# A change to a kernel

A Trainium2 kernel in raw Bass. Each change is traced through the code before it is run; then its result is given, and at the end why.

## The inputs

From the reference program:

~~~python
D_MODEL = 1024
BATCH = 1
SEQ = 512
DEPTH = 2
DEC_BATCH = 8
DEC_SEQ = 1
PAST_LEN = 1024
PAGE_SIZE = 128
F32 = jnp.float32
HEAD_DIM = 64
POOL_WINDOWS = (2, 4, 8, 16)
POOL_GROUPS = len(POOL_WINDOWS)
POOL_DIM = D_MODEL // 4
POOL_GROUP = POOL_DIM // POOL_GROUPS
POOL_BUF = max(POOL_WINDOWS) - 1
NSA_DIM = D_MODEL - POOL_DIM
NSA_HEADS = NSA_DIM // HEAD_DIM
NSA_KV_HEADS = 4
NSA_REP = NSA_HEADS // NSA_KV_HEADS
KV_DIM = NSA_KV_HEADS * HEAD_DIM
CMP_LEN = 32
CMP_STRIDE = 16
SLC_LEN = 64
SLC_TOP = 16
WINDOW = 512
QBLOCK = 128
IN_DIM_EVEN = POOL_DIM + NSA_DIM + 6 * KV_DIM + 3 * NSA_HEADS
RWKV_HEAD = 64
RWKV_HEADS = D_MODEL // RWKV_HEAD
DECAY_LORA = 64
AAA_LORA = 64
MV_LORA = 32
GATE_LORA = 128
LN_X_EPS = 64e-5
D_FF = 4 * D_MODEL
PLE_DIM = 256
RMS_EPS = 1e-6
N_EVEN = (DEPTH + 1) // 2
N_ODD = DEPTH // 2
NEG_INF = -1e30
SEL_BIG = 1e9
kernel_name = 'pool_nsa_rwkv7_hybrid_step'
~~~

The reference program's inputs, by name, type and shape:

~~~text
x_prompt: float32 [1, 512, 1024]
x_sample: float32 [8, 1, 1024]
cache_k: float32 [1, 80, 128, 2, 4, 64]
cache_v: float32 [1, 80, 128, 2, 4, 64]
page_table: int32 [8, 8]
state_win_k: float32 [1, 8, 512, 4, 64]
state_win_v: float32 [1, 8, 512, 4, 64]
state_pool: float32 [1, 8, 15, 256]
state_shift: float32 [1, 8, 1024]
state_wkv: float32 [1, 8, 16, 64, 64]
p_prompt: float32 [2, 1, 512, 256]
p_sample: float32 [2, 8, 1, 256]
norm_mix: float32 [2, 1024]
norm_mlp: float32 [2, 1024]
norm_ple: float32 [2, 1024]
mlp_w1: float32 [2, 1024, 4096]
mlp_w2: float32 [2, 4096, 1024]
ple_proj: float32 [2, 256, 1024]
ple_gate: float32 [2, 1024, 1024]
even_w_in: float32 [1, 1024, 2596]
even_w_out: float32 [1, 1024, 1024]
pool_w: float32 [1, 4, 64, 64]
pool_scale: float32 [1, 256]
q_gain: float32 [1, 64]
k_gain: float32 [1, 3, 64]
cmp_pe: float32 [1, 2, 32, 64]
cmp_w: float32 [1, 2, 32, 64, 64]
rwkv_mu: float32 [1, 6, 1024]
rwkv_wr: float32 [1, 1024, 1024]
rwkv_wk: float32 [1, 1024, 1024]
rwkv_wv: float32 [1, 1024, 1024]
rwkv_wo: float32 [1, 1024, 1024]
rwkv_w0: float32 [1, 1024]
rwkv_w1: float32 [1, 1024, 64]
rwkv_w2: float32 [1, 64, 1024]
rwkv_a0: float32 [1, 1024]
rwkv_a1: float32 [1, 1024, 64]
rwkv_a2: float32 [1, 64, 1024]
rwkv_v0: float32 [0, 1024]
rwkv_v1: float32 [0, 1024, 32]
rwkv_v2: float32 [0, 32, 1024]
rwkv_g1: float32 [1, 1024, 128]
rwkv_g2: float32 [1, 128, 1024]
rwkv_kk: float32 [1, 1024]
rwkv_ka: float32 [1, 1024]
rwkv_rk: float32 [1, 16, 64]
rwkv_lnw: float32 [1, 1024]
rwkv_lnb: float32 [1, 1024]
~~~

## The kernel

This version passes the check below. Parts that the changes do not touch are left out, as marked.

~~~python
import math
from contextlib import ExitStack
import numpy as np
import concourse.bass as bass
from concourse import mybir
F32 = mybir.dt.float32
F32R = mybir.dt.float32r
I32 = mybir.dt.int32
ALU = mybir.AluOpType
ACT = mybir.ActivationFunctionType
AX = mybir.AxisListType
D, SEQ, NS, PAST, PAGE = 1024, 512, 8, 1024, 128
T = SEQ + NS
HT = T // 2
KC = D // 128
HD, HEADS, GROUPS, REP = 64, 12, 4, 3
# ... lines 17 to 23 left out
RING = 4
# ... lines 25 to 27 left out
CH = 64
NCH = SEQ // CH
# ... lines 30 to 39 left out
U_R = U_T0 + TAIL
U_WO = U_R + 12
# ... lines 42 to 67 left out
    heads = np.array([(2 * gp + g2) * REP + r for gp in range(2) for r in range(REP) for g2 in range(2)])
# ... lines 69 to 96 left out
    lv = []
# ... lines 98 to 100 left out
    lv = np.stack(lv, 1).astype(np.float32)
# ... lines 102 to 110 left out
def build(nc, a, o):
    with ExitStack() as top:
        sb = lambda ctx, name, shape, dt=F32: ctx.enter_context(nc.sbuf_tensor(name, shape, dt))
        layer0_sems = []
        in_layer0 = []
        def sem(name):
            if not in_layer0:
                return top.enter_context(nc.semaphore(name))
            layer0_sems.append(nc.alloc_semaphore(name=name))
            return layer0_sems[-1]
        P = top.enter_context(nc.psum_tensor("P", [128, 8, 512], F32))
# ... lines 122 to 124 left out
        ident = sb(top, "ident", [128, 128])
        ones = sb(top, "ones", [128, 128])
        headones = sb(top, "headones", [128, 128])
        rstd = sb(top, "rstd", [128, T])
        full = sb(top, "full", [128, KC, T])
# ... lines 130 to 132 left out
        stores = sem("stores")
# ... lines 134 to 153 left out
        dve_step = sem("dve_step")
        act_step = sem("act_step")
        state = {"split": 0, "unit": 0, "tile": 0, "norm": 0, "stage": 0, "stores": 0, "half": 0, "early": 0,
                 "late": 0, "hid": 0, "sig": 0, "part": 0}
        used_up = {}
        class Chain:
            def __init__(self, eng, s, key):
                self.eng, self.sem, self.key = eng, s, key
                state.setdefault(key, 0)
            def __call__(self, ins):
                state[self.key] += 1
                ins.then_inc(self.sem, 1)
                self.eng.wait_ge(self.sem, state[self.key])
# ... lines 167 to 171 left out
        def stream_weights(sp, upto, between=None):
            upto = min(upto, NU)
            for u in range(state["unit"], upto):
                if between:
                    between(u)
                if u >= RING:
                    sp.wait_ge(wsplit_ready, u - RING + 1)
                sp.dma_start(ring[:, u % RING, :], a["weights"][stored_at(u)]).then_inc(weight_in[u % RING], 16)
            state["unit"] = max(upto, state["unit"])
# ... lines 181 to 301 left out
        def norm_dve(dve, step, i, dst, col, halves_of=None, n=0):
# ... lines 303 to 343 left out
            dve.reciprocal(rstd[:, :], rstd[:, :]).then_inc(rvar_ready, 1)
# ... lines 345 to 351 stand in the diff
                u = [sb(ctx, f"u{n}{layer}", [128, KC, T], F32R) for n in "hl"]
                hid = [sb(ctx, f"hid{n}{layer}", [128, HC, T], F32R) for n in "hl"]
# ... lines 354 to 357 left out
                block = ctx.enter_context(nc.Block(no_gpsimd_drain=True))
# ... lines 359 to 386 left out
                x_hid = [take_splits(HC) for _ in range(2)]
# ... lines 388 to 393 stand in the diff
                def _(sp):
# ... lines 395 to 401 left out
                    sp.dma_start(pl, a["p"][layer]).then_inc(stage_in, 16)
# ... lines 403 to 408 stand in the diff
                    weight_rests(pool, units[1:], ws)
                @block.tensor
                def _(pe):
# ... lines 412 to 421 left out
                                  t_gate + 3: lambda: pe.wait_ge(var_taken, at2 + 1)})
# ... lines 423 to 428 stand in the diff
                        split_head(act, full[:, k, :], xs[0][:, k, :])
                    weight_head(act, out[1], units, ws)
                    act.wait_ge(xsplit_ready, x_0 + KC)
                    for m in range(KC):
                        late_act(act, at1, m, t_out + m, c_1, u[0])
                        if m % 2:
# ... lines 435 to 442 stand in the diff
                            act.wait_ge(hid_squared, hid0 + HC * b + m + 1)
# ... lines 444 to 450 stand in the diff
                                late_act(act, at2, m, t_down + m, c_2, u[0])
# ... lines 452 to 462 left out
                def _(dve):
                    step = Chain(dve, dve_step, "dve")
                    def add_product_tile(t, m):
                        dve.wait_ge(tile_done, t + m + 1)
                        hv = halves(h[:, m, :])
                        dve.tensor_tensor(hv, hv, tile(t + m), ALU.add).then_inc(tile_free, 1)
                    def add_and_prepare(t, at, x0, col):
                        for m in range(KC):
                            add_product_tile(t, m)
# ... lines 472 to 477 stand in the diff
                        split_rest(dve, x_0 + k, full[:, k, :], xs[0][:, k, :], xs[1][:, k, :])
# ... lines 479 to 482 left out
                    for b, (up, t, down, t_down) in enumerate(halves_):
                        for m in range(HC + 1):
                            if m < HC:
                                dve.wait_ge(tile_done, t + m + 1)
                                if m >= 2 or b:
                                    dve.wait_ge(hid_squared, hid0 + HC * b + m - 1)
# ... lines 489 to 491 left out
# ... lines 492 to 500 stand in the diff
# ... lines 501 to 514 left out
        def layer0():
            with ExitStack() as c0:
# ... lines 517 to 563 left out
                with ExitStack() as c1:
# ... lines 565 to 576 left out
                    SS = spare[:, 0:NCOL]
# ... lines 578 to 616 left out
                    def _(pool):
                        weight_rests(pool, units, ws)
                        pool.wait_ge(xn_ready, (e + 1) * KC)
                        pool.memset(zr[:, :], 0.0).then_inc(zr_cleared, 1)
                    @block.sync
                    def _(sp):
                        stream_weights(sp, U_IN + 6)
                        sp.dma_start(pe_[:, :, :], a["cmp_pe"]).then_inc(cmp_in, 16)
                        for g2 in range(2):
                            r = slice(64 * g2, 64 * g2 + 64)
                            sp.dma_start(cw[r, :, :, :], a["cmp_w"][r, :, :, r]).then_inc(cmp_in, 16)
                        stream_weights(sp, U_OUT)
                        sp.wait_ge(wsplit_ready, U_IN + 7)
                        for dst, src in ((wgl, "wgl"), (to_rows, "to_rows"), (from_rows, "from_rows_wide")):
                            sp.dma_start(dst, a[src]).then_inc(stage_in, 16)
# ... lines 632 to 780 left out
                    def _(act):
                        for b in range(2):
                            for gp in range(2):
                                act.wait_ge(turned, 2 * b + gp + 1)
                                act.activation(Vt[:, b, :, gp * 128:(gp + 1) * 128],
                                               P[:, 2 * b + gp, :].rearrange("p (t d) -> p t d", t=NQ),
                                               ACT.Copy).then_inc(vcopied, 1)
                        act.wait_ge(turned, 5)
                        act.activation(Vn[:, :, :], P[0:NS, 4, :].rearrange("p (b d) -> p b d", b=2),
                                       ACT.Copy).then_inc(vcopied, 1)
# ... lines 791 to 1217 left out
        def attention(mix, Z, gates, Vt, Vn, VCt, VCp, PcT, KB, pages, bias, dist, samegs, blockno, own_head, SS,
                      s_done, prompt_scores_of_pair):
            with ExitStack() as ctx:
                SB, LAG = 6, 4
# ... lines 1222 to 1247 left out
                with nc.Block(no_gpsimd_drain=True) as block:
# ... lines 1249 to 1402 left out
                    def _(pool):
                        for w in range(NP):
                            pool.wait_ge(f_ready, w + 1)
                            n = width(w)
                            for b in range(2):
                                for g2 in range(2 - b):
                                    j = 2 * g2 + b
                                    x = S[:, w % SB, j, 0:n]
                                    mm = pool.tensor_scalar(x, x, st[:, w % SB, 4 + j:5 + j], None, ALU.mult)
                                mm.then_inc(pr_ready, 1)
                    @block.vector
                    def _(dve):
# ... lines 1415 to 1478 left out
                        add = lambda c, n, ps: step(dve.tensor_tensor(SS[:, c:c + n], ps, bias[:, c:c + n], ALU.add))
# ... lines 1480 to 1514 left out
                        dve.sem_inc(osb_ready, 1)
                        copy_out(NP // NQ - 1)
# ... lines 1517 to 1523 stand in the diff
                    K, V, L, N_ = (sb(c1, n, [128, KC, T]) for n in ("K", "V", "L", "N_"))
                    tg = sb(c1, "tg", [128, T])
                    twa = sb(c1, "twa", [128, T])
# ... lines 1527 to 1529 left out
                    mix_and_project(R, K, V, L, N_, twa, tg, wa2, inv, kk_root)
# ... lines 1531 to 1541 stand in the diff
                                 "Y": sb(c2, "Y", [128, 5, 2, 4, CH]),
# ... lines 1543 to 1550 stand in the diff
                xm = [sb(ctx, "xm" + n, [128, KC, T], F32R) for n in "hl"]
# ... lines 1552 to 1557 left out
                SQ, N_ = xn, xx
# ... lines 1559 to 1585 left out
                    def _(sp):
                        for dst, src in ((low[0][:, :, 0:64], a["rwkv_w1"]), (low[0][:, :, 64:128], a["rwkv_a1"]),
                                         (low[0][:, :, 128:256], a["rwkv_g1"]), (prev[:, :, :], a["state_shift"]),
                                         (to_rows[:, :, :], a["to_rows"][:, 0:KC, :]),
                                         (wa2[0:64, :], a["rwkv_w2"]), (wa2[64:128, :], a["rwkv_a2"])):
                            sp.dma_start(dst, src).then_inc(stage_in, 16)
                        sp.wait_ge(xn_ready, (e + 1) * KC)
                        sp.dma_start(o["shift"], xn[:, :, SEQ - 1:T]).then_inc(stores, 16)
                        stream_weights(sp, U_WO + 1)
                    @block.gpsimd
                    def _(pool):
                        weight_rests(pool, units, ws)
# ... lines 1598 to 1639 left out
                        def heads(j):
                            src = PROJ[j][2]
                            for k in range(KC):
                                act.wait_ge(mixed, j * KC + k + 1)
                                if j and k < KC - 1:
                                    act.wait_ge(chunk_used, (KC - 1) * (j - 1) + k + 1)
                                elif j:
                                    act.wait_ge(tile_done, firsts[j - 1] + KC)
                                split_head(act, src[:, k, :], xm[0][:, k, :])
# ... lines 1649 to 1753 left out
                    def _(sp):
                        sp.dma_start(from_rows[:, :, :], a["from_rows"]).then_inc(rows_in_, 16)
                        sp.dma_start(start["restart"][:, :, :], a["restart"]).then_inc(stage_in, 16)
                        sp.dma_start(start["ident2"][:, :], a["ident2"]).then_inc(stage_in, 16)
                    @block.gpsimd
                    def _(pool):
                        pool.memset(start["S"][:, :, :], 0.0).then_inc(start["s_ready"], 1)
                        pool.memset(start["Y"][:, :, :, :, :], 0.0).then_inc(start["y_zero"], 1)
                        for m in range(KC):
                            pool.wait_ge(kb_read, m + 1)
                            pool.wait_ge(s_made, m + 1)
                            pool.tensor_tensor(A[:, m, :], A[:, m, :], N_[:, m, :], ALU.mult).then_inc(kka_ready, 1)
                        pool.wait_ge(kka_ready, KC)
# ... lines 1767 to 1839 left out
        def decays(dve, step, c, L, start):
# ... lines 1841 to 1843 left out
# ... lines 1844 to 1850 stand in the diff
                ident2, E, Y, S = (start[n] for n in ("ident2", "E", "Y", "S"))
# ... lines 1852 to 1866 left out
                X = rstd[:, 0:512].rearrange("p (n t) -> p n t", n=KC)
# ... lines 1868 to 1879 left out
                half_rows = [(p, slice(64 * p, 64 * p + 64)) for p in range(2)]
                blocks = lambda x, lv, odd: x.rearrange("p (m two w) -> p m two w", two=2, w=1 << lv)[:, :, odd, :]
# ... lines 1882 to 1887 stand in the diff
                        for dst, src in ((tri, "tri"), (level, "level")):
                            sp.dma_start(dst, a[src]).then_inc(stage_in, 16)
                        for c in range(NCH):
                            sp.wait_ge(til_ready, c + 1)
# ... lines 1892 to 1897 stand in the diff
                    G_BANK = (2, 3, 6, 7)
                    @block.tensor
                    def _(pe):
                        def scores(c, q):
                            pe.wait_ge(til_ready, c + 1)
# ... lines 1903 to 1947 left out
                        def x_part(c):
# ... lines 1949 to 1953 left out
                            for n in range(KC):
                                at = slice(n * CH, (n + 1) * CH)
# ... lines 1956 to 1970 left out
                        def o_part(c, hf):
                            pe.wait_ge(sa_ready, c + 1)
                            for n in range(4 * hf, 4 * hf + 4):
                                at = slice(n * CH, (n + 1) * CH)
# ... lines 1975 to 1984 left out
                        def s_part(c):
                            for n in range(KC):
                                at = slice(n * CH, (n + 1) * CH)
                                for p, r in half_rows:
                                    pe.matmul(P[r, 5, at], tm[r, c % 2, 1, n, :], SA[r, n, :], start=True, stop=False)
                                for p, r in half_rows:
# ... lines 1991 to 1996 stand in the diff
                            turn(0, j)
                        for c in range(NCH + 1):
                            before, after = c > 0, c + 1 < NCH
                            for lv in range(LEV + 1):
                                if c < NCH:
# ... lines 2002 to 2009 stand in the diff
# ... lines 2010 to 2020 left out
# ... lines 2021 to 2026 stand in the diff
                            for p, r in half_rows:
# ... lines 2028 to 2031 left out
                    def _(act):
                        by_n = lambda bank: P[:, bank, :].rearrange("p (n t) -> p n t", n=KC)
# ... lines 2034 to 2044 left out
                        def y_copy(c, lv):
                            for hf in range(2):
                                act.wait_ge(y_done, tu_no(c, lv, hf))
                                act.activation(blocks(Y[:, lv - 1, hf, :, :].rearrange("p n t -> p (n t)"), lv, 0),
                                               compact(P[:, hf, 0:128], lv), ACT.Copy).then_inc(y_ready, 1)
                        def xc(c):
                            act.wait_ge(x_done, c + 1)
                            act.activation(X[:, :, :], by_n(4), ACT.Copy).then_inc(x_ready, 1)
                        def sac(c):
                            act.wait_ge(sa_done, c + 1)
                            act.activation(SA[:, :, :], by_n(5), ACT.Copy).then_inc(sa_ready, 1)
# ... lines 2056 to 2061 stand in the diff
                        copies(0)
                        for c in range(NCH + 1):
                            for lv in range(LEV + 1):
                                if lv == 1:
                                    act.wait_ge(y_zero, 1)
                                if c < NCH and lv:
# ... lines 2068 to 2073 stand in the diff
                                exps(c + 2)
# ... lines 2075 to 2080 stand in the diff
                            t = slice(c * CH, (c + 1) * CH)
                            pool.tensor_tensor(R[:, :, t], R[:, :, t], K[:, :, t], ALU.mult).then_inc(start["rk_ready"], 1)
# ... lines 2083 to 2092 left out
                                pool.wait_ge(sa_done, c)
# ... lines 2094 to 2104 stand in the diff
                        def tilde_sources(c):
# ... lines 2106 to 2145 left out
                        def tu(c, lv):
                            w = 1 << lv
                            for hf in range(2):
# ... lines 2149 to 2155 left out
                                else:
                                    dve.tensor_tensor(Uf[:, 4 * hf:4 * hf + 4, 32:64], Um(hf)[:, :, 32:64],
                                                      P[:, hf, 256:384].rearrange("p (n t) -> p n t", n=4),
                                                      ALU.add).then_inc(tu_ready, 1)
                        def new_state(c):
                            dve.wait_ge(s_done, c + 1)
                            dve.wait_ge(o_done, c + 1)
                            step(dve.tensor_tensor(S[:, :, :], S[:, :, :],
                                                   P[:, 5, :].rearrange("p (n t) -> p n t", n=KC), ALU.add))
# ... lines 2165 to 2170 stand in the diff
                        dve.wait_ge(stage_in, landed)
                        for q in range(4):
                            mask(0, q)
                        for c in range(NCH + 1):
                            before, after = c > 0, c + 1 < NCH
                            for lv in range(LEV + 1):
                                if c < NCH:
                                    tu(c, lv) if lv else tu_first(c)
                                if after and lv == 1:
# ... lines 2180 to 2185 stand in the diff
                                    mask(c + 1, 2 * (lv - 3))
# ... lines 2187 to 2260 stand in the diff
                pick = sb(ctx, "pick", [128, 128])
# ... lines 2262 to 2279 left out
                spread_read = sem("n_spread_read")
# ... lines 2281 to 2291 left out
                with nc.Block(no_gpsimd_drain=True) as block:
                    @block.sync
# ... lines 2294 to 2299 stand in the diff
                        pool.tensor_tensor(R[:, :, SEQ:T], R[:, :, SEQ:T], K[:, :, SEQ:T], ALU.mult).then_inc(rk_ready, 1)
                        pool.tensor_tensor(head_rk[:, :, :], headones[:, :].unsqueeze(1).to_broadcast([128, KC, 128]),
                                           vec[:, V_RK:V_RK + KC].unsqueeze(2).to_broadcast([128, KC, 128]),
                                           ALU.mult).then_inc(head_rk_ready, 1)
# ... lines 2304 to 2402 left out
        with nc.Block(no_gpsimd_drain=True) as block:
            @block.sync
            def _(sp):
                sp.dma_start(h[:, :, :], a["x"]).then_inc(fixed_in, 16)
                sp.dma_start(vec[:, :], a["vec"]).then_inc(fixed_in, 16)
                sp.dma_start(ones[:, :], a["ones"]).then_inc(fixed_in, 16)
                sp.dma_start(ident[:, :], a["ident"]).then_inc(fixed_in, 16)
                sp.dma_start(headones[:, :], a["headones"]).then_inc(fixed_in, 16)
                stream_weights(sp, RING)
                sp.wait_ge(fixed_in, 80)
        in_layer0.append(True)
        layer0()
# ... lines 2415 to 2422 stand in the diff
                sp.dma_start(o["y"], h[:, :, :]).then_inc(stores, 16)
                state["stores"] += 16
                sp.wait_ge(stores, state["stores"])
def kernel(**inputs):
# ... lines 2427 to 2451 left out
    two = lambda v: np.concatenate([v, v])[:, None]
# ... lines 2453 to 2500 left out
    rows = lambda v: v.transpose(2, 1, 0).reshape(v.shape[2], -1)
# ... lines 2502 to 2504 left out
    pr, sa = slice(0, SEQ), slice(SEQ, T)
# ... lines 2506 to 2519 left out
~~~

## The check

Each version is built for the chip and then run in the instruction-level simulator with its race detector on. The run must end, and the outputs must be finite and agree with the reference within bounds. A version can fail by a data race, a semaphore race, a deadlock, NaN or inf, wrong values, a read of memory that it has not written, or a refusal by the build. The simulator fills memory that was never written with NaN and refuses most reads of bytes that still belong to an earlier tile.

## Change 1, to the kernel above

~~~diff
--- before.py
+++ after.py
@@ -345,7 +345,7 @@
         def late_root(act, i):
             act.wait_ge(rvar_ready, i + 1)
             act.activation(rstd[:, :], rstd[:, :], ACT.Sqrt).then_inc(rstd_ready, 1)
-        def tail(layer, u0):
+        def tail(layer, u0, sample=None):
             HC = FF // 128 // 2
             with ExitStack() as ctx:
                 ws = sb(ctx, f"ws_t{layer}", [128, 2, 2, UW], F32R)
@@ -388,6 +388,16 @@
                 x_2 = take_splits(KC)
                 x_pl = take_splits(2)
                 c_1, c_2 = V_MLP + KC * layer, V_PLE + KC * layer
+                if sample:
+                    STEPS = 5
+                    state_row = lambda s: full[:, 2 + s % 2, 0:KC * HD]
+                    line_row = lambda x: full[:, 4 + x % 4, 0:KC * HD]
+                    line_no = lambda s, v: 3 * s + v
+                    last_use = lambda x: STEPS * (x // 3) + (1, 3, 5)[x % 3]
+                    state_in = [sem(f"state_in{i}") for i in range(2)]
+                    line_in = [sem(f"line_in{i}") for i in range(4)]
+                    state_step = sem("state_step")
+                    state_out = sem("state_out")
                 bank = lambda t: (t + 3) // 2 % 2 * 4 + 2
                 ready = lambda pe, n: (lambda k: pe.wait_ge(xsplit_ready, n + k + 1))
                 @block.sync
@@ -403,6 +413,8 @@
                     stream_weights(sp, u0 + 4 + TAIL + RING, move_window if layer == 0 else None)
                     if layer:
                         sp.wait_ge(windows_moved, 32 * NS)
+                    if sample:
+                        sp.wait_ge(state_out, 16 * NS)
                 @block.gpsimd
                 def _(pool):
                     pool.wait_ge(xsplit_ready, x_0 + KC)
@@ -423,6 +435,40 @@
                     dense(pe, t_proj, proj, ws, pls, nk=2, cols=D, times=4, chunk_ready=ready(pe, x_pl))
                 @block.scalar
                 def _(act):
+                    def load_state(s):
+                        if s >= 2:
+                            act.wait_ge(state_out, 16 * (s - 1))
+                        act.dma_start(state_row(s), a["state_wkv"][:, s, :, :].rearrange("p n j -> p (n j)"))\
+                           .then_inc(state_in[s % 2], 16)
+                    def load_line(x):
+                        if x >= 4:
+                            act.wait_ge(state_step, last_use(x - 4))
+                        line = sample["rows"][x % 3].rearrange("p (s n) j -> p s (n j)", n=KC)
+                        for p in range(2):
+                            act.dma_start(line_row(x)[64 * p:64 * p + 64, :],
+                                          line[p, x // 3, :].unsqueeze(0).to_broadcast([64, KC * HD]))\
+                               .then_inc(line_in[x % 4], 16)
+                    def store_state(s):
+                        act.wait_ge(state_step, STEPS * (s + 1))
+                        act.dma_start(o["wkv_s"][:, s, :, :].rearrange("p n j -> p (n j)"), state_row(s))\
+                           .then_inc(state_out, 16)
+                    def sample_moves(steps):
+                        if not sample:
+                            return
+                        if steps == 0:
+                            act.wait_ge(sample["rows_out"], 16 * 6)
+                            for s in range(2):
+                                load_state(s)
+                            for x in range(4):
+                                load_line(x)
+                            return
+                        if steps % STEPS == 0:
+                            store_state(steps // STEPS - 1)
+                        if steps % STEPS == 1 and 2 <= steps // STEPS + 1 < NS:
+                            load_state(steps // STEPS + 1)
+                        for x in range(4, 3 * NS):
+                            if last_use(x - 4) == steps:
+                                load_line(x)
                     for k in range(KC):
                         if k % 2 == 0:
                             first_head(act, out[0], k // 2, ws)
@@ -435,8 +481,15 @@
                             weight_head(act, out[m // 2] + 2, units, ws)
                     late_root(act, i1)
                     for b, (up, t, down, t_down) in enumerate(halves_):
+                        if b:
+                            for i in range(4):
+                                sample_moves(HC + 2 * KC - 4 + i)
                         for m in range(HC):
                             act.wait_ge(tile_free, t + m + 1)
+                            if b == 0:
+                                sample_moves(m)
+                            elif m <= 8:
+                                sample_moves(2 * HC + m)
                             if m >= 2:
                                 act.wait_ge(xsplit_ready, x_hid[b] + m - 1)
                             act.activation(sqr[:, m % 2, :], act_[:, m % 2, :], ACT.Square).then_inc(hid_squared, 1)
@@ -444,7 +497,12 @@
                             split_head(act, sqr[:, m % 2, :], hid[0][:, m, :])
                             if m % 2:
                                 weight_head(act, up[m // 2] + 2, units, ws)
+                        if b and sample:
+                            act.wait_ge(state_out, 16 * NS)
                         for m in range(0, KC, 2):
+                            if b == 0 and m:
+                                for i in range(4):
+                                    sample_moves(HC + 2 * m - 4 + i)
                             for d in down[m:m + 2]:
                                 weight_head(act, d + 2, units, ws)
                             if b:
@@ -472,6 +530,25 @@
                             if m:
                                 late_dve(dve, at, m - 1, x0, col, *u)
                         late_dve(dve, at, KC - 1, x0, col, *u)
+                    def sample_step(i):
+                        if not sample:
+                            return
+                        s, at = i // STEPS, i % STEPS
+                        by = lambda f: sample["factors"][:, f, KC * s:KC * (s + 1)].unsqueeze(2).to_broadcast([128, KC, HD])
+                        heads = lambda x: x.rearrange("p (n j) -> p n j", n=KC)
+                        if i:
+                            dve.wait_ge(state_step, i)
+                        if at == 0:
+                            dve.wait_ge(state_in[s % 2], 16 * (s // 2 + 1))
+                        if at in (0, 1, 3):
+                            x = line_no(s, (at + 1) // 2)
+                            dve.wait_ge(line_in[x % 4], 32 * (x // 4 + 1))
+                        if at in (1, 3):
+                            mm = dve.tensor_tensor(heads(line_row(x)), heads(line_row(x)), by(at // 2), ALU.mult)
+                        else:
+                            x = line_no(s, at // 2)
+                            mm = dve.tensor_tensor(state_row(s), state_row(s), line_row(x), ALU.add if at else ALU.mult)
+                        mm.then_inc(state_step, 1)
                     for k in range(KC):
                         if k % 2 == 0:
                             first_rest(dve, out[0], k // 2, part, ws)
@@ -492,9 +569,16 @@
                             if m:
                                 split_rest(dve, x_hid[b] + m - 1, sqr[:, (m - 1) % 2, :], hid[0][:, m - 1, :],
                                            hid[1][:, m - 1, :])
+                            if b == 0 and m < HC:
+                                sample_step(m)
+                            elif b and m < 8:
+                                sample_step(2 * HC + m)
                         if b == 0:
                             for m in range(KC):
                                 add_product_tile(t_down, m)
+                                if m % 2:
+                                    for i in range(4):
+                                        sample_step(HC + 2 * m - 2 + i)
                     add_and_prepare(t_last, at2, x_2, c_2)
                     for k in range(2):
                         split_rest(dve, x_pl + k, pl[:, k, :], pls[0][:, k, :], pls[1][:, k, :])
@@ -1517,7 +1601,7 @@
                         dve.wait_ge(oturned, 1)
                         step(dve.tensor_copy(mix[:, 2:KC, SEQ:T].rearrange("p c s -> p s c"),
                                              P[:, 1, 0:6 * NS].rearrange("p (s c) -> p s c", s=NS)))
-        def layer1():
+        def layer1(sample):
             with ExitStack() as c0:
                 R = full
                 with ExitStack() as c1:
@@ -1531,11 +1615,10 @@
                     A = sb(c1, "A", [128, KC, T])
                     ident2 = sb(c1, "ident2", [128, 64])
                     dec_ready = sem("dec_ready")
-                    dg_ready = sem("dg_ready")
                     rows_landed = sem("rows_landed")
                     rk_ready = sem("rk_ready")
                     with ExitStack() as c2:
-                        start = {"ident2": ident2, "dec_ready": dec_ready, "dg_ready": dg_ready,
+                        start = {"ident2": ident2, "dec_ready": dec_ready,
                                  "rows_landed": rows_landed, "rk_ready": rk_ready,
                                  "restart": sb(c2, "restart", [128, KC, CH + 1]),
                                  "E": sb(c2, "E", [128, 2, KC, CH + 1]),
@@ -1543,8 +1626,7 @@
                                  "S": sb(c2, "S1", [128, KC, CH])}
                         start.update((n, sem("w_" + n)) for n in ("ls_ready", "ep_done", "em_done", "s_ready", "y_zero"))
                         rates(R, K, L, A, N_, twa, wa2, inv, kk_root, start)
-                        chunks(R, K, V, L, A, N_, twa, start)
-                    sample_state(R, K, V, L, A, N_, ident2, dec_ready, dg_ready, rows_landed)
+                        chunks(R, K, V, L, A, N_, twa, start, sample)
                     output(R, K, V, L, tg, rk_ready)
         def mix_and_project(R, K, V, xn, xx, twa, tg, wa2, inv, kk_root):
             with ExitStack() as ctx:
@@ -1844,7 +1926,7 @@
             step(dve.tensor_scalar(Ls[:, :, 1:], L[:, :, c * CH:(c + 1) * CH], -math.exp(-0.5), None, ALU.mult))
             dve.tensor_tensor_scan(flat(Lc), flat(start["restart"][:, :, :]), flat(Ls), 0.0, ALU.mult, ALU.add)\
                .then_inc(start["ls_ready"], 1)
-        def chunks(R, K, V, L, A, N_, twa, start):
+        def chunks(R, K, V, L, A, N_, twa, start, sample):
             with ExitStack() as ctx:
                 tri = twa[:, 0:128]
                 level = twa[:, 128:512].rearrange("p (l t) -> p l t", l=6)
@@ -1882,6 +1964,22 @@
                 compact = lambda x, lv: x.rearrange("p (m w) -> p m w", w=1 << lv)
                 y_no = lambda c, lv, hf: 2 * (c * LEV + lv - 1) + hf + 1
                 tu_no = lambda c, lv, hf: 2 * (c * (LEV + 1) + lv) + hf + 1
+                by_rows = lambda x: x.rearrange("p (s n) -> p s n", n=KC)
+                samples_of = lambda x: x[:, :, SEQ:T].rearrange("p n s -> p s n")
+                row_pack = lambda v: K[:, v, 0:NS * KC]
+                key_query = K[:, 3, 0:2 * NS * KC].rearrange("p (x two) -> p x two", two=2)
+                scalar_pack = K[:, 4, 0:2 * NS * KC]
+                rows_out = K[0:NS * KC, 5, 0:3 * 128]
+                part_a, part_b = K[:, 6, 0:NS * KC], K[:, 7, 0:NS * KC]
+                turned_state = lambda s: N_[:, :, s * CH:(s + 1) * CH]
+                TURN_BANK = (2, 3, 6, 7)
+                pack_ready = sem("w_pack_ready")
+                state_turned = sem("w_state_turned")
+                even_ready = sem("w_even_ready")
+                odd_ready = sem("w_odd_ready")
+                rows_turned = sem("w_rows_turned")
+                rows_copied = sem("w_rows_copied")
+                sample_done = sem("w_sample_done")
                 with nc.Block(no_gpsimd_drain=True) as block:
                     @block.sync
                     def _(sp):
@@ -1892,6 +1990,12 @@
                             sp.dma_start(A[:, :, c * CH:(c + 1) * CH], a["state_wkv"][:, c, :, :])\
                               .then_inc(start["rows_landed"], 16)
                         sp.wait_ge(start["rows_landed"], 16 * NCH)
+                        sp.wait_ge(rows_copied, 1)
+                        for v in range(3):
+                            for p in range(2):
+                                at = v * 128 + p * HD
+                                sp.dma_start(sample["rows"][v, p], rows_out[:, at:at + HD]).then_inc(sample["rows_out"], 16)
+                        sp.wait_ge(sample["rows_out"], 16 * 6)
                         sp.wait_ge(x_ready, NCH + 1)
                         sp.dma_start(o["wkv_p"], X[:, :, :]).then_inc(stores, 16)
                         sp.wait_ge(stores, state["stores"])
@@ -1991,6 +2095,33 @@
                                     mm = pe.matmul(P[r, 5, at], tm[r, c % 2, 2, n, :], tm[r, c % 2, 0, n, :],
                                                    start=False, stop=True)
                             mm.then_inc(s_done, 1)
+                        def turn_state(s):
+                            if s == 0:
+                                pe.wait_ge(start["rows_landed"], 16 * NS)
+                            if s >= 4:
+                                pe.wait_ge(odd_ready if s % 2 else even_ready, (s - 4) // 2 + 1)
+                            for n in range(KC):
+                                for p, r in half_rows:
+                                    mm = pe.matmul(P[r, TURN_BANK[s % 4], n * HD:(n + 1) * HD],
+                                                   A[r, n, s * HD:(s + 1) * HD], ident2[r, :], start=True, stop=True)
+                            mm.then_inc(state_turned, 1)
+                        def turn_rows():
+                            pe.wait_ge(pack_ready, 1)
+                            for v in range(3):
+                                pe.matmul(P[0:NS * KC, 0, v * 128:(v + 1) * 128], row_pack(v), ident[:, :],
+                                          start=True, stop=True)
+                            pe.matmul(P[:, 0, 384:512], headones[:, :], scalar_pack, start=True, stop=True)\
+                              .then_inc(rows_turned, 1)
+                        def state_products():
+                            pe.wait_ge(even_ready, NS // 2)
+                            pe.wait_ge(odd_ready, NS // 2)
+                            for s in range(NS):
+                                for n in range(KC):
+                                    x = KC * s + n
+                                    for p, r in half_rows:
+                                        mm = pe.matmul(P[r, 1, 2 * x:2 * x + 2], N_[r, n, s * HD:(s + 1) * HD],
+                                                       key_query[r, x, :], start=True, stop=True)
+                            mm.then_inc(sample_done, 1)
                         for q in range(4):
                             scores(0, q)
                         for j in range(3):
@@ -2002,8 +2133,15 @@
                                     times_t(c, lv)
                                 if before and lv == 0:
                                     x_part(c - 1)
+                                if c == NCH and lv == 0:
+                                    for s in range(4):
+                                        turn_state(s)
                                 if before and lv == 1:
                                     sa_part(c - 1)
+                                if c == NCH and lv == 1:
+                                    turn_rows()
+                                    turn_state(4)
+                                    turn_state(5)
                                 if before and lv == 2:
                                     o_part(c - 1, 1)
                                 if after and lv in (3, 4):
@@ -2021,6 +2159,9 @@
                                 if after and lv == 5:
                                     turn(c + 1, 1)
                                     turn(c + 1, 2)
+                        turn_state(6)
+                        turn_state(7)
+                        state_products()
                         pe.wait_ge(s_ready, NCH + 1)
                         pe.wait_ge(o_read, NCH)
                         for n in range(KC):
@@ -2056,6 +2197,10 @@
                         def oc(c):
                             act.wait_ge(o_done, c + 1)
                             act.activation(L[:, :, c * CH:(c + 1) * CH], by_n(4), ACT.Copy).then_inc(o_read, 1)
+                        def odd_state(s):
+                            act.wait_ge(til_ready, NCH)
+                            act.wait_ge(state_turned, s + 1)
+                            act.activation(turned_state(s), by_n(TURN_BANK[s % 4]), ACT.Copy).then_inc(odd_ready, 1)
                         exps(1)
                         act.activation(L[:, :, SEQ:T], L[:, :, SEQ:T], ACT.Exp, scale=-math.exp(-0.5))\
                            .then_inc(start["dec_ready"], 1)
@@ -2068,6 +2213,9 @@
                                     y_copy(c, lv)
                                 if c and lv < 3:
                                     (xc, sac, oc)[lv](c - 1)
+                                if c == NCH and lv < 3:
+                                    for s in ((1, 3), (5,), (7,))[lv]:
+                                        odd_state(s)
                             if c + 1 < NCH:
                                 copies(c + 1)
                             if c + 2 < NCH:
@@ -2075,6 +2223,17 @@
                         xc(NCH)
                     @block.gpsimd
                     def _(pool):
+                        def pack_samples():
+                            pool.wait_ge(start["dec_ready"], 1)
+                            for v, x in enumerate((L, A, K)):
+                                pool.tensor_copy(by_rows(row_pack(v)), samples_of(x))
+                            half = lambda i: by_rows(key_query[:, :, i])
+                            pool.tensor_scalar(half(0), samples_of(N_), -1.0, None, ALU.mult)
+                            pool.tensor_tensor(half(1), samples_of(L), samples_of(R), ALU.mult)
+                            for i, x in enumerate((A, K)):
+                                at = slice(i * NS * KC, (i + 1) * NS * KC)
+                                pool.tensor_tensor(by_rows(scalar_pack[:, at]), samples_of(x), samples_of(R), ALU.mult)
+                            pool.tensor_copy(by_rows(sample["factors"][:, 1, :]), samples_of(V)).then_inc(pack_ready, 1)
                         pool.wait_ge(stage_in, landed)
                         for c in range(NCH):
                             pool.wait_ge(til_ready, c + 1)
@@ -2094,11 +2253,8 @@
                             pool.tensor_copy(Uf[:, :, 0:32].rearrange("p (h n) t -> p h n t", h=2),
                                              TU[:, :, 256:512].rearrange("p h (n t) -> p h n t", n=4)[:, :, :, 0:32])\
                                 .then_inc(uf_ready, 1)
-                        for c in range(NCH):
-                            pool.tensor_tensor(N_[:, :, c * CH:(c + 1) * CH],
-                                               ident2[:, :].unsqueeze(1).to_broadcast([128, KC, CH]),
-                                               N_[:, :, SEQ + c:SEQ + c + 1].to_broadcast([128, KC, CH]),
-                                               ALU.mult).then_inc(start["dg_ready"], 1)
+                            if c == 2:
+                                pack_samples()
                     @block.vector
                     def _(dve):
                         step = Chain(dve, dve_step, "dve")
@@ -2165,6 +2321,23 @@
                             dve.tensor_tensor(S[:, :, :], S[:, :, :],
                                               Eend[:, c % 3, :].unsqueeze(2).to_broadcast([128, KC, CH]), ALU.mult)\
                                .then_inc(s_ready, 1)
+                        def even_state(s):
+                            dve.wait_ge(state_turned, s + 1)
+                            dve.tensor_copy(turned_state(s), P[:, TURN_BANK[s % 4], :].rearrange("p (n j) -> p n j", n=KC))\
+                               .then_inc(even_ready, 1)
+                        def copy_rows():
+                            dve.wait_ge(rows_turned, 1)
+                            dve.tensor_copy(rows_out, P[0:NS * KC, 0, 0:3 * 128]).then_inc(rows_copied, 1)
+                        def sample_outputs():
+                            by_key, values = sample["factors"][:, 0, :], sample["factors"][:, 1, :]
+                            y = P[:, 1, 0:2 * NS * KC].rearrange("p (x two) -> p x two", two=2)
+                            dve.wait_ge(pack_ready, 1)
+                            step(dve.tensor_tensor(part_b, values, P[:, 0, 448:512], ALU.mult))
+                            dve.wait_ge(sample_done, 1)
+                            dve.tensor_tensor(part_b, part_b, y[:, :, 1], ALU.add)
+                            step(dve.tensor_copy(by_key, y[:, :, 0]))
+                            step(dve.tensor_tensor(part_a, by_key, P[:, 0, 384:448], ALU.mult))
+                            step(dve.tensor_tensor(samples_of(L), by_rows(part_a), by_rows(part_b), ALU.add))
                         tilde_sources(0)
                         tilde_targets(0)
                         decays(dve, step, 1, L, start)
@@ -2180,6 +2353,11 @@
                                     tilde_sources(c + 1)
                                 if after and lv == 2:
                                     tilde_targets(c + 1)
+                                if c == NCH and lv < 3:
+                                    for s in ((0, 2), (4,), (6,))[lv]:
+                                        even_state(s)
+                                        if s == 2:
+                                            copy_rows()
                                 if before and lv == 3:
                                     new_state(c - 1)
                                 if after and lv in (3, 4):
@@ -2187,74 +2365,7 @@
                                     mask(c + 1, 2 * (lv - 3) + 1)
                             if c + 2 < NCH:
                                 decays(dve, step, c + 2, L, start)
-        def sample_state(R, K, V, L, A, N_, ident2, dec_ready, dg_ready, rows_landed):
-            with ExitStack() as ctx:
-                S = lambda s: A[:, :, s * HD:(s + 1) * HD]
-                dg = sb(ctx, "dg", [128, NS, KC, HD])
-                tmp = sb(ctx, "tmp", [128, NS, KC, HD])
-                sa = sb(ctx, "sa", [128, NS, KC])
-                spread = sem("spread")
-                spread_read = sem("spread_read")
-                out_ready = sem("out_ready")
-                state["stores"] += 16 * NS
-                VECS = 5
-                with nc.Block(no_gpsimd_drain=True) as block:
-                    @block.sync
-                    def _(sp):
-                        stream_weights(sp, U_WO + RING)
-                        sp.wait_ge(out_ready, 1)
-                        for s in range(NS):
-                            sp.dma_start(o["wkv_s"][:, s, :, :], S(s)).then_inc(stores, 16)
-                        sp.wait_ge(stores, state["stores"])
-                    @block.tensor
-                    def _(pe):
-                        for v in range(VECS):
-                            for s in range(NS):
-                                n = NS * v + s
-                                pe.wait_ge(dg_ready, n + 1)
-                                if v:
-                                    pe.wait_ge(spread_read, n - NS + 1)
-                                x = dg[:, s, :, :] if v else N_[:, :, s * HD:(s + 1) * HD]
-                                pe.matmul(P[:, s, :].rearrange("p (n j) -> p n j", n=KC), headones[:, :], x,
-                                          start=True, stop=True).then_inc(spread, 1)
-                    @block.gpsimd
-                    def _(pool):
-                        pool.wait_ge(dec_ready, 1)
-                        for v, x in ((1, L), (2, A), (3, K), (4, R)):
-                            for s in range(NS):
-                                if v > 1:
-                                    pool.wait_ge(spread, NS * (v - 1) + s + 1)
-                                pool.tensor_tensor(dg[:, s, :, :],
-                                                   ident2[:, :].unsqueeze(1).to_broadcast([128, KC, HD]),
-                                                   x[:, :, SEQ + s:SEQ + s + 1].to_broadcast([128, KC, HD]),
-                                                   ALU.mult).then_inc(dg_ready, 1)
-                    @block.vector
-                    def _(dve):
-                        step = Chain(dve, dve_step, "dve")
-                        dve.wait_ge(rows_landed, 16 * NS)
-                        ps = lambda s: P[:, s, :].rearrange("p (n j) -> p n j", n=KC)
-                        for v in range(VECS):
-                            for s in range(NS):
-                                dve.wait_ge(spread, NS * v + s + 1)
-                                x, y = S(s), tmp[:, s, :, :]
-                                if v == 0:
-                                    step(dve.tensor_tensor(y, x, ps(s), ALU.mult))
-                                    mm = dve.tensor_reduce(sa[:, s, :], y, AX.X, ALU.add, negate=True)
-                                elif v == 1:
-                                    mm = dve.tensor_tensor(x, x, ps(s), ALU.mult)
-                                elif v < 4:
-                                    by = sa[:, s, :] if v == 2 else V[:, :, SEQ + s]
-                                    step(dve.tensor_tensor(y, ps(s), by.unsqueeze(2).to_broadcast([128, KC, HD]),
-                                                           ALU.mult))
-                                    mm = dve.tensor_tensor(x, x, y, ALU.add)
-                                else:
-                                    step(dve.tensor_tensor(y, x, ps(s), ALU.mult))
-                                    mm = dve.tensor_reduce(sa[:, s, :], y, AX.X, ALU.add)
-                                mm.then_inc(spread_read, 1)
-                                dve.wait_ge(spread_read, NS * v + s + 1)
-                            if v == 3:
-                                dve.sem_inc(out_ready, 1)
-                        step(dve.tensor_copy(L[:, :, SEQ:T].rearrange("p n s -> p s n"), sa[:, :, :]))
+                        sample_outputs()
         def output(R, K, V, O, tg, rk_ready):
             with ExitStack() as ctx:
                 g2 = sb(ctx, "g2", [128, D])
@@ -2294,6 +2405,7 @@
                     def _(sp):
                         sp.dma_start(g2[:, :], a["rwkv_g2"]).then_inc(stage_in, 16)
                         sp.dma_start(pick[:, :], a["pick"]).then_inc(stage_in, 16)
+                        stream_weights(sp, U_WO + RING)
                     @block.gpsimd
                     def _(pool):
                         pool.memset(small[:, 0:1], 64e-5).then_inc(eps_ready, 1)
@@ -2415,8 +2527,11 @@
         in_layer0.clear()
         nc.clear_and_free_semaphores(layer0_sems)
         tail(0, U_OUT)
-        layer1()
-        tail(1, U_WO)
+        with ExitStack() as both:
+            sample = {"factors": sb(both, "factors", [128, 2, NS * KC]), "rows_out": sem("sample_rows_out"),
+                      "rows": nc.dram_tensor("sample_rows", [3, 2, NS * KC, HD], F32, kind="Internal").ap()}
+            layer1(sample)
+            tail(1, U_WO, sample)
         with nc.Block(no_gpsimd_drain=True) as block:
             @block.sync
             def _(sp):
~~~

### Trace

1. Hunks in order.
 - `tail` gains `sample`, with semaphores `state_in`, `line_in`, `state_step`, `state_out`. `state_row` is `full[:, 2..3, 0:512]` and `line_row` is `full[:, 4..7, 0:512]`.
 - `sp` in `tail` waits `state_out` 128.
 - `act` calls `sample_moves` at 41 points; `dve` runs 40 `sample_step`s.
 - `layer1` and `chunks` lose `dg_ready` and `sample_state`.
 - `chunks` gains views in K and N_, seven semaphores and a row store to DRAM.
 - PE gains `turn_state` (banks 2, 3, 6, 7), `turn_rows` (bank 0) and `state_products` (bank 1).
 - ACT and DVE copy the turned states; pool packs; DVE makes the outputs.
 - `stream_weights(sp, U_WO + RING)` moves to `output`; `factors` and the DRAM rows are new.

2. Arithmetic. The removed code gave sa = -S·N_, S·=L, S+=A·sa, S+=K·V, y=S·R. Expanded, y = S·(L·R) + sa·(A·R) + V·(K·R). `key_query` holds -N_ and L·R. `headones` times `scalar_pack` gives A·R at 384:448 and K·R at 448:512. `part_b` takes 448:512 with `values`, `part_a` takes 384:448 with `by_key`. All are indexed (s n), x = 8s+n. The formula matches.

3. Transposition. `matmul(..., A[r, n, s..], ident2[r, :])` yields A's block transposed, with key on partitions. Then `N_[r, n, ..]` as stationary and `key_query[r, x, :]` as moving sum over keys, so the value index is on partitions, as `V` has it. The two halves use different row tiles but also different quadrants (partitions 0-63 and 64-127), which the Trainium skill's PSUM page reports as clean within one bank. Every group is a single `start=True, stop=True` matmul, so cleared bits spoil no sum.

4. Pool pack at c==2. Are K columns 0:128 still live? It runs after `til_ready` 3 and after pool's own R·K for chunks 0 to 2. The sync queue overwrites A's chunk c after the same `til_ready` c+1. The tilde bodies are left out, so the K reads inside them are not visible. The seven other writes are disjoint, and `pack_ready` sits on the last. Each core finishes its share of one instruction before the next, and completion needs all eight cores, so the last completion covers the earlier ones. `L` is read after `dec_ready`.

5. Rows. `turn_rows` writes bank 0 at c==8, lv 1, after `sa_part(7)`, which consumes Uf made from the last bank 0 and 1 reads (its waits are partly left out). `copy_rows` waits `rows_turned`. `K[0:64,5,0:384]` belongs to chunks 0-5, dead at c==8. `sp` waits `rows_copied`, issues six DMAs and waits 96. Each is [64,64] on both sides, and `line[p, s]` is 512 long. Closed by `sp.wait_ge(sample["rows_out"], 16 * 6)`.

6. Turn banks. States 0..3 go to 2, 3, 6, 7. State 4 waits `even_ready` 1, 5 `odd_ready` 1, 6 `even_ready` 2, 7 `odd_ready` 2: each names the copy of the state four earlier. First use: G of chunk 7 was masked by DVE at c==6, and ACT's `copies(7)` precedes its `y_copy(7, ..)`, on which PE's level products at c==7 depend. N_ is overwritten by ACT after `til_ready` 8, by DVE after its own tilde work.

7. Deadlock at c==8?
 - PE: x_part(7), turns 0-3, sa_part(7), rows, turns 4-5, o and s parts, then turns 6-7 and the products.
 - DVE: even 0, 2, `copy_rows`, even 4, even 6, then `new_state(7)`.
 - ACT: xc, odd 1 and 3, sac, odd 5, oc, odd 7.
 
 sa_part needs xc, which precedes odd 1. o_part needs sac, which precedes odd 5. Even 6 waits for turn 6, after the PE loop, and nothing printed there needs `new_state(7)`; `s_ready` 9 is waited only after `state_products`. No cycle.

8. `sample_outputs`. The add into `part_b` is unchained, but the following `step` copy completes later on the in-order queue and is waited for before `part_b` is read. Its own input was chained by the first `step`. No instruction has two PSUM inputs. `L`'s sample columns are written after `pack_ready`.

9. Step coverage in `tail`, HC = 16. ACT moves: 0-15; 16-19, 20-23, 24-27 at m = 2, 4, 6; 28-31 at the start of b=1; 32-40. DVE steps: 0-15; 16-31 in fours at odd m; 32-39. Every number occurs once, in order.

10. Do ACT and DVE block each other? ACT at m waits `tile_free` t+m+1, which DVE gives after step m-1; moves(m) needs at most `state_step` m. Step 10 needs line 6 (moves 5) and state 2 (moves 6). At m=2 of the down loop, ACT needs steps up to 18, so DVE must get past tiles 0 and 1. Heads through `down[3]` are already issued at m=0, so PE can finish them. For 28-31, tile 7 needs `down[7]`, whose head was issued at m=4. Move 40 needs step 39, done at DVE m=7. Open ends: none.

11. Semaphore counts. `line_in[x%4]` gets 32 per line, and a reload waits for the last use (1, 3, 5 in each five), itself past the previous full count. `load_state(s)` waits 16(s-1), issued at move 5(s-1)+1, when exactly s-1 stores have been issued, so no later store can fill the count. Stores 6 and 7 may overlap, but only 128 is waited after them.

12. Does `full` have another user meanwhile? ACT's `act.wait_ge(xsplit_ready, x_0 + KC)` ends the input splits before the first load. `act_`, `sqr` and `pl` are allocated in left-out lines, so an alias with rows 2..7 is not visible. `act.wait_ge(state_out, 16 * NS)` precedes the second norm's `late_act`.

13. Moved stream: `output` streams to U_WO+3, needing `wsplit_ready` up to U_WO, met by the mixing units. Removed `stores` increments go together with their DMAs, and `wkv_s` is covered by `state_out`. `factors` adds 512 bytes per partition; the total cannot be formed from the printed lines.

14. Weighing: no printed line fails. The riskiest new access is the reload of `full` rows by DMA while DVE computes on them, closed by `act.wait_ge(state_step, last_use(x - 4))` and the `state_out` wait. Residual risk lies in left-out allocations and the bytes total. The forecast is a pass.

Verdict before the run: it passes the check (chance of passing: 76 in 100).

### Result

The version passed the check.

## Why change 1 passed

A near version deadlocked:

~~~text
DeadlockException: Deadlock detected!
simulate(): machine quiescent with 18 timeline(s) still parked — deadlock:
  core 0 I-20886: parked on SemWait { wait: SyncWait { sync_type: semaphore, id: 109, ant_name: Some("wsplit_ready"), wait_mode: sem_ge_imm, wait_value: Some(87), wait_reg: None }, receive_overhead_ns: 0 }
  core 0 I-20963: parked on SemWait { wait: SyncWait { sync_type: semaphore, id: 108, ant_name: Some("whead_ready"), wait_mode: sem_ge_imm, wait_value: Some(87), wait_reg: None }, receive_overhead_ns: 35 }
[cut]
~~~

From that version to this one:

~~~diff
--- before.py
+++ after.py
@@ -482,4 +482,7 @@
                     late_root(act, i1)
                     for b, (up, t, down, t_down) in enumerate(halves_):
+                        if b:
+                            for i in range(4):
+                                sample_moves(HC + 2 * KC - 4 + i)
                         for m in range(HC):
                             act.wait_ge(tile_free, t + m + 1)
~~~

The place most easily broken is the hand-spread schedule: `act` must issue every move that `dve` waits for, over loops of different lengths. The down loop covers moves 16 to 27, at m = 2, 4 and 6, and the second hidden loop starts at 32. Moves 28 to 31 come only from `sample_moves(HC + 2 * KC - 4 + i)` under `if b:`.

Without that line, move 28 never loads line 20, move 30 never stores state 5 or loads line 21, and move 31 never loads state 7 or line 22. Step 33 of `dve` waits `line_in[0]` for 32·(20//4+1) = 192. The loads of lines 0, 4, 8, 12 and 16 give only 160, and nothing later adds to it. `dve` stops there. `act` then likely stops at the `tile_free` wait of the next trip, whose release lies in left-out lines, so no more weight heads are made.

The message shows waits on `whead_ready` and `wsplit_ready`, each for 87. These are likely downstream of the stop; the printed part does not name the `line_in` wait. The deciding rule comes from the code: a wait is met only by increments that are issued.

On a chip. No chip run of this version is shown, and a pass in the simulator leaves that open.

The trace in hindsight. The forecast was right. Step 9 decided it, by listing moves 28-31 at the start of b=1; step 10 showed that those moves do not block `act` and `dve` on each other. One sentence of step 3 overstates its source: the PSUM page reports different quadrants of one bank as clean for two different engines, while for two TensorE writes it quotes that different row tiles cannot access one bank at the same time and gives a measured error only within one quadrant. Steps 4, 6, 10 and 12 rest partly on left-out lines: the tilde reads of K, the mask and copy order, the release of `tile_free`, and the allocation of `act_`, `sqr` and `pl`. The result settles these doubts for the simulator, and the space for `factors` for the build.

To carry over. When moves issued by one engine are spread over loops for another engine's numbered steps, list every move number and check that none is skipped between one loop's end and the next one's start. For each step's wait, add up the increments actually issued.
